# A change to a kernel

A Trainium2 kernel in raw Bass. Each change is traced through the code before it is run; then its result is given, and at the end why.

## The inputs

From the reference program:

~~~python
D_MODEL = 1024
BATCH = 1
SEQ = 512
DEPTH = 1
MIX_WIDTH = D_MODEL
SSM_WIDTH = MIX_WIDTH // 2
ATTN_WIDTH = MIX_WIDTH - SSM_WIDTH
SSM_GROUP = 16
SSM_GROUPS = SSM_WIDTH // SSM_GROUP
SSM_STATE = 64
HEAD_DIM = 64
N_HEADS = ATTN_WIDTH // HEAD_DIM
IDX_HEADS = 8
IDX_DIM = 64
TOPK_MAX = 256
QBLOCK = 32
NUM_BUCKETS = 32
MAX_DISTANCE = 128
EPS = 1e-6
DT_MIN = 1e-3
DT_MAX = 1e-1
SPLITS = (SSM_WIDTH, SSM_WIDTH, ATTN_WIDTH, ATTN_WIDTH, ATTN_WIDTH, ATTN_WIDTH,
          IDX_HEADS * IDX_DIM, IDX_DIM, IDX_HEADS)
IN_WIDTH = 2 * SSM_WIDTH + 4 * ATTN_WIDTH + IDX_HEADS * IDX_DIM + IDX_DIM + IDX_HEADS
RET_HEADS = 4
RET_DK = 128
RET_DV = 256
RET_CHUNK = 128
GLA_HEADS = 4
GLA_DK = 128
GLA_DV = 256
GLA_RANK = 16
GLA_TAU = 16.0
GLA_LOG_GATE_MIN = -1.0
GLA_CHUNK = 64
SWA_Q_HEADS = 16
SWA_KV_HEADS = 4
SWA_HEAD_DIM = 64
SWA_WINDOW = 128
N_BRANCH = 3
BRANCH_WIDTH = RET_HEADS * RET_DV
D_FF = -(-8 * D_MODEL // (3 * 256)) * 256
NORM_EPS = 1e-6
GN_EPS = 1e-5
def setup_inputs(seed=0):
    out = dict(first_inputs(seed))
    for name, value in second_inputs(seed + 1).items():
        if name != "x":
            out[name + "_2"] = value
    return out
def setup_inputs(seed=0):
    import zlib
    import numpy as np
    out = dict(_drawn_inputs(seed))
    spreads = {}
    factors = {'rel_bias': 2.826,
     'norm_g': 4.743,
     'b_ada': 7.967,
     'q_gain': 8.0,
     'k_gain': 8.0,
     'a_re': 64.0,
     'a_im': 64.0,
     'log_dt': 64.0,
     'b_re': 64.0,
     'b_im': 64.0,
     'c_re': 64.0,
     'c_im': 64.0,
     'b_glu': 64.0,
     'ret_norm_b_2': 18.232,
     'attn_sinks_2': 51.139,
     'norm_mix_post_2': 4.848,
     'ret_norm_w_2': 7.289,
     'gla_w_alpha2_2': 3.169,
     'gla_b_alpha_2': 8.0,
     'gla_norm_w_2': 6.835,
     'norm_ffn_pre_2': 3.573,
     'norm_ffn_post_2': 4.953}
    for name, (base, spread) in spreads.items():
        noise = np.random.default_rng([zlib.crc32(name.encode()), seed]).standard_normal(out[name].shape)
        drawn = base * np.exp(spread * noise) if base else spread * noise
        out[name] = __import__('jax').numpy.asarray(drawn.astype(out[name].dtype))
    for name, factor in factors.items():
        out[name] = (out[name] * factor).astype(out[name].dtype)
    return out
~~~

## The kernel

This version passes the check below. Parts that the changes do not touch are left out, as marked.

~~~python
from contextlib import ExitStack
import numpy as np
import concourse.bass as bass
from concourse import mybir
P = 128
SEQ = 512
D = 1024
KT = D // P
TT = SEQ // P
WC = 256
EPS_RMS = 1e-6
EPS_GN = 1e-5
GROUPS, GCH, NSTATE = 32, 16, 64
PAIRS = GROUPS // 2
STEPS = 8
CHUNKS = SEQ // STEPS
HEADS = 8
TOPK = 128
# ... lines 19 to 24 stand in the diff
GLA_CHUNK = 64
TURN = 6.283185
ROUNDER = 12582912.0
VEC_SIZES = [("c", 8), ("norm_g", 8), ("b_ada", 24), ("q_gain", 1), ("k_gain", 1), ("b_glu", 4),
             ("norm_mix_pre", 8), ("norm_mix_post", 8), ("ret_w", 8), ("ret_b", 8), ("gla_b", 4),
             ("gla_w", 8), ("norm_ffn_pre", 8), ("norm_ffn_post", 8), ("sinks", 16)]
VEC = {}
_at = 0
for _name, _n in VEC_SIZES:
    VEC[_name] = (_at, _at + _n)
    _at += _n
VECS = _at
def _cols(name, c0, n, kt=KT, row0=0):
    return [(name, row0, kt, [(c0 + i * WC, WC)]) for i in range(n // WC)]
KV2 = 7184
def swa_heads(m):
    return 8 * (m // 4) + m % 4, 8 * (m // 4) + 4 + m % 4
STAGES = [
    ("ada_shift_scale", [t for i in range(4) for c in (0, 1024) for t in _cols("w_ada", c + i * WC, WC)]),
# ... lines 44 to 61 left out
    ("merge2", [t for p in range(4) for t in _cols("w_in2", 9744 + p * WC, WC)
                + _cols("w_branch2", p * WC, WC)]),
# ... lines 64 to 68 left out
    ("merge0", [t for p in range(4) for t in _cols("w_in2", 7696 + p * WC, WC)
                + _cols("w_branch0", p * WC, WC)]),
    ("gla_g", _cols("w_in2", 5120, 1024)),
    ("merge1", [t for p in range(4) for t in _cols("w_in2", 8720 + p * WC, WC)
                + _cols("w_branch1", p * WC, WC)]),
    ("out2", _cols("w_out2", 0, 1024)),
    ("ffn_up", [t for p in range(D_FF // WC) for t in _cols("w_gate", p * WC, WC)
                + _cols("w_up", p * WC, WC)]),
    ("ffn_down", [("w_down", k * D, min(KT, FT - k * KT), [(c * WC, WC)])
# ... lines 78 to 82 left out
RAW_SLOTS = 3
# ... lines 84 to 98 left out
class Group:
    def __init__(self, index, kts, split0):
        self.g = index
# ... lines 102 to 122 left out
def hybrid_blocks(nc, wstream, xT, vecs, consts, head_rows, onehot, rel_bias, ssm_vec, ssm_b, ssm_c, d_skip,
# ... lines 124 to 126 left out
    G, STREAM = plan()
    SPLIT_TILES = sum(kind == "split" for kind, _, _ in STREAM)
    SPLIT_AT = [i for i, (kind, _, _) in enumerate(STREAM) if kind == "split"]
# ... lines 130 to 134 left out
    with ctx:
# ... lines 136 to 145 left out
        def sem(name):
            return ctx.enter_context(nc.semaphore(name))
# ... lines 148 to 165 left out
        (w_raw,), (w_lo,) = views([("room_w", [P, RAW_SLOTS, KT, WC], f32)],
                                  [("w_raw", [P, RAW_SLOTS, KT, WC], f32)], [("w_lo", [P, RAW_SLOTS, KT, WC], f32r)])
        w_hi = sb("w_hi", [P, 2, KT, WC], f32r)
# ... lines 169 to 179 left out
        (h_hi, h_lo, win_re, win_im, bb_re, bb_im, b_re, b_im, c_re, c_im, sv, pw_re, pw_im, tmp, btab, mrow, grow, silu_g, silu_w,
# ... lines 181 to 184 left out
         gq, gk, gv, kdT, ebl, ga, al2, rst, la, lb, eb, kd, am, st, mo, w_wide, g_hi, g_lo) = placed(
            (H0, "h_hi", [P, KT, SEQ], f32r), (H0 + 16 * K, "h_lo", [P, KT, SEQ], f32r),
            (F0 + 16 * K, "win_re", [P, PAIRS, P], f32), (F0 + 24 * K, "win_im", [P, PAIRS, P], f32),
            *[(F0 + 82 * K + i * K, n, [P, PAIRS, GCH], f32)
              for i, n in enumerate(("bb_re", "bb_im", "b_re", "b_im", "c_re", "c_im"))],
# ... lines 190 to 197 left out
            *[(X0 + 4 * K * i, n, [P, PAIRS, CHUNKS], f32) for i, n in enumerate(("xa", "xb", "ga_", "gb_"))],
# ... lines 199 to 215 left out
            (F0 + 68 * K, "svd", [P, TT, WC], f32), (F0 + 72 * K, "lg", [P, 2, 4, 256], f32),
# ... lines 217 to 223 left out
            *[(F0 + (64 + 2 * i) * K, n, [GCH if n in ("ga", "al2") else P, SEQ], f32)
              for i, n in enumerate(("ga", "al2", "rst", "la", "lb", "eb", "kd"))],
            (F0 + 95 * K, "am", [P, TT, P], f32), (F0 + 88 * K, "st", [P, 7, 256], f32),
            (F0 + 32 * K, "mo", [P, KT, SEQ], f32), (F0 + 90 * K, "w_wide", [P, KT, WC], f32r),
# ... lines 228 to 231 left out
        raw_loaded = [sem(f"raw_loaded{i}") for i in range(RAW_SLOTS)]
        raw_used = sem("raw_used")
        w_high = sem("w_high")
        w_low = sem("w_low")
# ... lines 236 to 247 left out
        ki_copied, ki_doubled, wi_ready, wi_row, wi_psum, mod_row, gate_row = sem("ki_copied"), sem("ki_doubled"), sem("wi_ready"), sem("wi_row"), sem("wi_psum"), sem("mod_row"), sem("gate_row")
        az_ready, tanh_ready, tanh_used = sem("az_ready"), sem("tanh_ready"), sem("tanh_used")
        x_act, kr_psum, k_ready, heads_loaded = sem("x_act"), sem("kr_psum"), sem("k_ready"), sem("heads_loaded")
        silu_zero, c_ready, ada_done, mod_ready = sem("silu_zero"), sem("c_ready"), sem("ada_done"), sem("mod_ready")
        setup_trig, trig_ready = sem("setup_trig"), sem("trig_ready")
        turns_ready, rotation_ready = sem("turns_ready"), sem("rotation_ready")
        win_ready, wint_psum, wint_act, wint_dve = sem("win_ready"), sem("wint_psum"), sem("wint_act"), sem("wint_dve")
        cl_ready, strip_psum, strip_act, strip_dve = sem("cl_ready"), sem("strip_psum"), sem("strip_act"), sem("strip_dve")
        strip_ready, toep_zero, toep_loaded = sem("strip_ready"), sem("toep_zero"), sem("toep_loaded")
        bias_psum, bias_copied, bias_stored, bias_loaded = sem("bias_psum"), sem("bias_copied"), sem("bias_stored"), sem("bias_loaded")
        u_act, u_stored, ut_loaded = sem("u_act"), sem("u_stored"), sem("ut_loaded")
        x_psum, state_ready, y_psum, y_act, y_dve = sem("x_psum"), sem("state_ready"), sem("y_psum"), sem("y_act"), sem("y_dve")
        zt_psum, z_ready, sig_ready, sig_used = sem("zt_psum"), sem("z_ready"), sem("sig_ready"), sem("sig_used")
        copied_act, copied_dve = sem("copied_act"), sem("copied_dve")
        rel_psum, relu_ready, rel_used = sem("rel_psum"), sem("relu_ready"), sem("rel_used")
        lg_psum, lg_ready, p_exp, p_norm = sem("lg_psum"), sem("lg_ready"), sem("p_exp"), sem("p_norm")
        lg_read, pt_psum, pt_ready, pv_psum, pv_read = sem("lg_read"), sem("pt_psum"), sem("pt_ready"), sem("pv_psum"), sem("pv_read")
# ... lines 265 to 271 stand in the diff
        gkd_ready, gkdT_psum, gkdT_ready, gla_loaded = sem("gkd_ready"), sem("gkdT_psum"), sem("gkdT_ready"), sem("gla_loaded")
        kv_psum, kv_read = sem("kv_psum"), sem("kv_read")
        merged_ready, mo_ready, x2_ready, dn_ready = sem("merged_ready"), sem("mo_ready"), sem("x2_ready"), sem("dn_ready")
        end_done = sem("end_done")
        y_tile, out_ready, out_stored = sem("y_tile"), sem("out_ready"), sem("out_stored")
        block = ctx.enter_context(nc.Block())
        STATS = ["norm0", "q", "k", "norm1", "post1", "norm2", "post2"]
        sizes = {"norm0": 8, "q": 4, "k": 4, "norm1": 8, "norm2": 8, "post1": 8, "post2": 8}
        PRESUM = ("norm0", "norm1", "post1", "norm2", "post2")
        SQ0, ROOT = {}, {}
        for i, name in enumerate(STATS):
            SQ0[name] = sum(sizes[n] for n in STATS[:i])
            ROOT[name] = i
        def v(name, m):
            a, _ = VEC[name]
            return vec[:, a + m:a + m + 1]
# ... lines 288 to 307 left out
        def end_cols(t):
            return slice(t * HALF, t * HALF + HALF)
        def narrow(x):
            return x.rearrange("p k c -> p (k c)")[:, 0:KT * N_IDX].rearrange("p (k c) -> p k c", c=N_IDX)
        def w_low_of(sl):
            return w_lo[:, SPLIT_AT[sl] % RAW_SLOTS, :, :]
# ... lines 314 to 333 left out
        REL_BANKS = (5, 6, 7, 3)
        LG_BANKS, PT_BANKS, PV_BANK = (3, 4), (5, 6), 7
        SL_BANKS, ST_BANKS, SV_BANK = (3, 4), (5, 6), 7
        SC_BANKS, O_BANKS, KV_BANKS = (3, 4), (5, 6), (3, 4)
        GO_BANKS, GS_BANK, GZ_BANK = (6, 7), 5, 7
        TURN_BANK = 7
        by_token = sqb[:, :, :].rearrange("p a (t c) -> p (a t) c", c=256)
        nroot, nrstd = small[:, 8:8 + TT], small[:, 12:12 + TT]
        bn, mv = small[:, 0:24].rearrange("p (t c) -> p t c", c=6), small[:, 24:32].rearrange("p (t c) -> p t c", c=2)
        hroot, hrstd = small[:, 32:36], small[:, 36:40]
        def kv_tile(n):
            return bank[KV_BANKS[n % 2]][:, n // 2 % 2 * 256:n // 2 % 2 * 256 + 256]
        def swa_at(n):
            return n // 8, n // 2 % TT, n % 2
        def merge_step(j):
            i, half = j // 2, j % 2
            return i, half, 2 * (i // 2) + half
        def prob(i, qt):
            return (sgb, sqb)[i // 2 % 2][:, i % 2, 0:P * (qt + 1)]
        SIG, n_sig = {}, 0
        for name, n in (("glu", 4), ("merge2", 8), ("ret_g", 8), ("merge0", 8), ("gla_g", 8),
                        ("merge1", 8), ("ffn_up", FT)):
            SIG[name] = n_sig
            n_sig += n
        PT_END = [32 + sum(1 if swa_at(m)[1] == 0 else 2 for m in range(n + 1)) for n in range(16)]
# ... lines 359 to 366 stand in the diff
        RET_FILL = [(gr, half) for name in ("ret_q", "ret_k", "ret_v") for gr in G[name] for half in range(2)]
        MERGE_FILL = {n: [(gr, half) for gr in G[f"merge{n}"] for half in range(2)] for n in (0, 2)}
        @block.sync
        def _(sp):
            for t, src in ((vec[:, :], vecs), (oh[:, :], onehot), (rb[:, :], rel_bias), (dsk[:, :], d_skip)):
                sp.dma_start(t, src).then_inc(in_small, 16)
            sp.dma_start(sv[:, 0:3, :], ssm_vec).then_inc(in_ssm, 16)
            for i in range(4):
                sp.dma_start(xr[:, 2 * i:2 * i + 2, :], xT[:, 2 * i:2 * i + 2, :]).then_inc(in_x[i], 16)
            sp.dma_start(cst[:, :], consts).then_inc(in_cst, 16)
            for i, (kind, n, (_, _, kt, _)) in enumerate(STREAM):
                if i == 3:
                    for t, src in ((b_re[:, :, :], ssm_b[0]), (b_im[:, :, :], ssm_b[1])):
                        sp.dma_start(t, src).then_inc(in_b, 16)
                if i == 10:
                    for t, src in ((c_re[:, :, :], ssm_c[0]), (c_im[:, :, :], ssm_c[1])):
# ... lines 383 to 386 left out
                if i >= RAW_SLOTS:
                    was, k, _ = STREAM[i - RAW_SLOTS]
# ... lines 389 to 392 left out
                if i == 8:
                    sp.dma_start(narrow(w_raw[:, i % RAW_SLOTS]),
                                 wstream[i][:, 0:KT * N_IDX].rearrange("p (t c) -> p t c", c=N_IDX)
                                 ).then_inc(raw_loaded[i % RAW_SLOTS], 16)
                    continue
                sp.dma_start(w_raw[:, i % RAW_SLOTS, 0:kt, :],
                             wstream[i][:, 0:kt * WC].rearrange("p (t c) -> p t c", c=WC)
                             ).then_inc(raw_loaded[i % RAW_SLOTS], 16)
# ... lines 401 to 407 left out
        def _(pool):
# ... lines 409 to 423 left out
                pool.dma_start(bass.AP(u_dram, (STEPS - 1 - step) * GCH * GROUPS * CHUNKS,
                                       [[CHUNKS, P // GCH], [GROUPS * CHUNKS, GCH], [P // GCH * CHUNKS, 4], [1, CHUNKS]]),
                               uf[:, :, step, :]).then_inc(u_stored, 16)
            pool.wait_ge(u_stored, 16 * STEPS)
            pool.dma_start(ut[:, :, :].rearrange("p g k -> p (g k)"), u_dram.ap()).then_inc(ut_loaded, 16)
            pool.wait_ge(rel_used, 32)
            pool.dma_start(sgb[0:HEADS, 0, :], head_rows).then_inc(heads_loaded, 16)
            pool.wait_ge(strip_ready, 1)
            pool.wait_ge(toep_zero, 1)
            for s in range(STEPS):
                r = (STEPS - 1 - s) * GCH
                pool.dma_start(toep[r:r + GCH, :, s * GCH:P],
                               strip[:, :, 0:P - s * GCH]).then_inc(toep_loaded, 16)
            pool.wait_ge(state_ready, 1)
            pool.memset(silu_g[:, :, :], 0.0).then_inc(silu_zero, 1)
            pool.wait_ge(y_psum, 4)
# ... lines 440 to 445 stand in the diff
            pool.dma_start(x1_dram, xr[:, :, :].rearrange("p t n -> p (t n)")).then_inc(x1_stored, 16)
            pool.wait_ge(act_low, AT["y0"] + 8)
            pool.dma_start(rst[:, :], reset).then_inc(gla_loaded, 16)
            pool.dma_start(al2[:, :], alpha2).then_inc(gla_loaded, 16)
            pool.wait_ge(x1_stored, 16)
            pool.wait_ge(act_low, AT["merged"] + 8)
            pool.dma_start(xr[:, :, :].rearrange("p t n -> p (t n)"), x1_dram).then_inc(x1_back, 16)
            pool.wait_ge(x1_back, 16)
        @block.tensor
        def _(pe):
            def mm(out, lhsT, rhs, start, stop):
                return pe.matmul(out, lhsT, rhs, start=start, stop=stop)
            def gemm_half(gr, half, kind, hi, lo, k0=0, permuted=False, need=None, count=1, counts=None,
                          ready=act_low, fill=None, quarters=None):
                kt, s = gr.kts[0], gr.s
                bk = pbanks(gr)[half]
                if uses(gr, half):
                    pe.wait_ge(bank_free[bk], uses(gr, half))
                if quarters is None:
                    pe.wait_ge(w_low, s + 1)
                wh, wl = hi_of(s), w_low_of(s)
                if kind == "fm":
                    c = slice(half * P, half * P + P)
# ... lines 469 to 478 left out
                else:
                    for t in (2 * half, 2 * half + 1):
                        out = bank[bk][:, (t % 2) * WC:(t % 2) * WC + WC]
                        for k in range(kt):
                            a = k0 + k
                            if need is not None and t == 0:
                                pe.wait_ge(act_low, need + k + 1)
                            if permuted:
                                ah, al = (x[:, a, t:SEQ:4] for x in (hi, lo))
                            else:
                                ah, al = (x[:, a, t * P:t * P + P] for x in (hi, lo))
                            mm(out, ah, wh[:, k, :], k == 0, False)
                            mm(out, ah, wl[:, k, :], False, False)
                            ins = mm(out, al, wh[:, k, :], False, k == kt - 1)
                            if fill is not None and k % 4 == 3 and (t % 2 == 0 or k < 4):
                                fill(2 * (t % 2) + k // 4)
                ins.then_inc(group_done, count)
            def gemm_unit(gr, half, k, hi, lo):
                s = gr.s
                bk = pbanks(gr)[half]
# ... lines 499 to 504 stand in the diff
                mm(out, wh[:, k, c], hi[:, k, :], k == 0, False)
                mm(out, wh[:, k, c], lo[:, k, :], False, False)
                ins = mm(out, wl[:, k, c], hi[:, k, :], False, k == KT - 1)
                if k == KT - 1:
                    ins.then_inc(group_done, 1)
            def gemm(gr, kind, hi, lo, k0=0, permuted=False, need=None, between=None, counts=None):
                gemm_half(gr, 0, kind, hi, lo, k0, permuted, need, counts=counts)
                if between is not None:
                    between()
                gemm_half(gr, 1, kind, hi, lo, k0, permuted, need)
            def gemm_long(gr, hi, lo, need):
                b = pbanks(gr)
                for half in range(2):
                    pe.wait_ge(bank_free[b[half]], uses(gr, half))
                n_tiles, k_all, k_at = len(gr.kts), sum(gr.kts), 0
                for j, kt in enumerate(gr.kts):
                    s = gr.s + j
                    pe.wait_ge(w_low, s + 1)
                    wh, wl = hi_of(s), w_low_of(s)
                    for half in range(2):
                        c = slice(half * P, half * P + P)
# ... lines 526 to 541 left out
            def ada_groups(name, i, lhs, out):
                tile, raw = G[name][i]
                pe.wait_ge(raw_loaded[tile % RAW_SLOTS], 16 * (tile // RAW_SLOTS + 1))
                for k in range(KT):
                    rows = slice(k % 4 * 32, k % 4 * 32 + 32)
                    ins = mm(out[rows, :], lhs[:, k, :], w_raw[:, tile % RAW_SLOTS, k, :], k < 4, k >= 4)
# ... lines 548 to 566 left out
            def presummed(name):
                pe.wait_ge(root_ready, ROOT[name])
                pe.wait_ge(presum_ready, PRESUM.index(name) + 1)
# ... lines 570 to 594 left out
            for i in range(8):
                ada_groups("ada_shift_scale", i, silu_w, bank[4 + i // 2][:, i % 2 * WC:i % 2 * WC + WC])
# ... lines 597 to 614 left out
            pe.wait_ge(w_low, gr.s + 1)
            wh, wl = narrow(w_hi[:, gr.s % 2]), narrow(w_low_of(gr.s))
# ... lines 617 to 631 left out
            def input_turns(part):
                if part == 0:
                    pe.wait_ge(win_ready, 1)
                src = (win_re, win_im)[part]
                for b in range(4):
                    if part:
# ... lines 638 to 644 left out
            def relevance(i0, i1):
                for i in range(i0, i1):
                    qt, h = i // 8, i % 8
                    hp = slice((h % 2) * 64, (h % 2) * 64 + 64)
# ... lines 649 to 679 left out
            for w, gr in enumerate(G["q"]):
# ... lines 681 to 703 left out
            def output_strips():
                for i in range(4):
                    for part in range(2):
                        bb, cl = ((bb_re, cl_re), (bb_im, cl_im))[part]
                        for q in range(4):
                            for r in range(2):
                                rows = slice(64 * r, 64 * r + 64)
                                out = bank[5 + r][32 * q:32 * q + GCH, i * P:i * P + P]
                                ins = mm(out, bb[rows, 4 * q + i, :], cl[rows, 4 * q + i, 0:P], part == 0, part == 1)
# ... lines 713 to 736 left out
            for i in range(2):
                ada_groups("ada_gate", i, silu_g, bank[3][:, i * WC:i * WC + WC])
            pe.wait_ge(state_ready, 1)
            pe.wait_ge(toep_loaded, 16 * STEPS)
            for q in range(4):
                pe.wait_ge(k_ready, q + 1)
                for i in range(4):
                    j = 4 * q + i
                    outs = [bank[4 + q][64 * r:64 * r + 64, i * P:i * P + P] for r in range(2)]
                    for g, cl in ((ga_, cl_re), (gb_, cl_im)):
                        for r in range(2):
                            rows = slice(64 * r, 64 * r + 64)
# ... lines 749 to 753 left out
            ada_groups("ada_gate", 2, silu_g, bank[3][:, 0:WC])
# ... lines 755 to 763 left out
            ada_groups("ada_gate", 3, silu_g, bank[3][:, WC:2 * WC])
# ... lines 765 to 770 left out
            def logits(j):
# ... lines 772 to 774 left out
                for r in range(2):
                    rows = slice(64 * r, 64 * r + 64)
# ... lines 777 to 795 left out
                    for r in range(2):
                        c = (2 * p + r) * 64
                        ins = mm(bank[PV_BANK][64 * r:64 * r + 64, p * P:p * P + P], v32[:, s, c:c + 64],
                                 pT[:, r, s, :], s == 0, s == qt)
                        if s == qt:
                            ins.then_inc(pv_psum, 1)
            logits(0)
            gemm_half(*GATE_HALVES[0], "fm", h_hi, h_lo)
            unit = 0
            for j in range(16):
                if j + 1 < 16:
                    logits(j + 1)
                transposes(j)
                if j:
                    values(j - 1)
                for _ in range(GATE_UNITS[j]):
# ... lines 812 to 817 stand in the diff
            pe.wait_ge(pv_read, 4)
            gemm_half(G["swa_k"][0], 0, "fm", g_hi, g_lo, need=0, ready=gain_low)
            last_stats("norm1")
            gemm_half(G["swa_k"][0], 1, "fm", g_hi, g_lo)
            gemm(G["swa_q"][0], "fm", g_hi, g_lo)
            for w in range(1, 4):
                gemm(G["swa_q"][w], "fm", h_hi, h_lo, need=AT["norm1"] if w == 1 else None)
            gemm(G["swa_v"][0], "tm", h_hi, h_lo)
            pe.wait_ge(copied_act, 5)
            pe.wait_ge(copied_dve, 5)
            def swa_logits(n):
                p, qb, hf = swa_at(n)
                if n:
                    pe.wait_ge(lg_read, 32 + 4 * n)
                k0 = max(qb - 1, 0) * P
                w = (qb + 1) * P - k0
                for i in range(2):
                    for r in range(2):
                        rows = slice(64 * r, 64 * r + 64)
# ... lines 837 to 919 left out
            for w, gr in enumerate(G["ret_g"]):
# ... lines 921 to 935 left out
            for h, gr in enumerate(G["gla_v"]):
# ... lines 937 to 945 left out
            def chunk_states(h, n0, n1):
                for n in range(n0, n1):
                    pr = slice((n % 2) * 64, (n % 2) * 64 + 64)
# ... lines 949 to 957 left out
            for h in range(4):
# ... lines 959 to 969 left out
                for e in range(2):
# ... lines 971 to 973 left out
                    for n in range(max(4 * e, 1), 4 * e + 4):
                        rows = slice(n % 2 * 64, n % 2 * 64 + 64)
# ... lines 976 to 989 left out
            for i, gr in enumerate(G["merge1"]):
# ... lines 991 to 994 left out
            for w, gr in enumerate(G["out2"]):
# ... lines 996 to 1002 left out
            wide = [(gr, half, hi_of(gr.s), w_low_of(gr.s)) for gr, half in
                    ((G["ffn_up"][0], 0), (G["ffn_up"][0], 1), (G["ffn_up"][1], 0))]
            pe.wait_ge(w_low, G["ffn_up"][1].s + 1)
# ... lines 1006 to 1008 left out
            for k in range(KT):
                pe.wait_ge(act_low, AT["norm2"] + k + 1)
                for gr, half, wh, wl in wide:
                    out, c = bank[pbanks(gr)[half]][:, :], slice(half * P, half * P + P)
# ... lines 1013 to 1018 left out
            pe.wait_ge(presum_ready, PRESUM.index("norm2") + 1)
# ... lines 1020 to 1024 left out
            def end_stats(t):
                s0 = SQ0["post2"] + 6 + 2 * t
                pe.wait_ge(root_ready, ROOT["post2"] + t)
                pe.wait_ge(presum_ready, PRESUM.index("post2") + 1)
                if t:
                    pe.wait_ge(out_ready, KT)
                tiles = [(stat_bank("post2")[:, i:i + 1], slice(i * P, i * P + P)) for i in (2 * t, 2 * t + 1)]
                for i, (out, c) in enumerate(tiles):
                    mm(out, rstd[:, c], ones[:, 0:1], i == 0, False)
                for half in range(2):
                    pe.wait_ge(sq_ready, s0 + half + 1)
                    for i, (out, c) in enumerate(tiles):
# ... lines 1037 to 1042 left out
            for t in range(2):
                for half in range(2):
                    pe.wait_ge(bank_free[end_bank(t, half)], end_uses(t, half))
                for j, kt in enumerate(gr.kts):
                    wh, wl = hi_of(gr.s + j), w_low_of(gr.s + j)
                    pe.wait_ge(w_low, gr.s + j + 1)
                    for half in range(2):
                        c = slice(half * P, half * P + P)
# ... lines 1051 to 1064 left out
        def _(act):
# ... lines 1066 to 1071 left out
            def split_high(s):
                if s >= SPLIT_TILES:
                    return
                i = SPLIT_AT[s]
                kt = STREAM[i][2][2]
                act.wait_ge(raw_loaded[i % RAW_SLOTS], 16 * (i // RAW_SLOTS + 1))
                if s >= 2 and s not in WIDE:
                    act.wait_ge(*tile_used(s - 2))
                if s == 0:
                    act.copy(narrow(hi_of(s)), narrow(w_raw[:, i % RAW_SLOTS])).then_inc(w_high, 1)
                    return
                act.copy(hi_of(s)[:, 0:kt, :], w_raw[:, i % RAW_SLOTS, 0:kt, :]).then_inc(w_high, 1)
# ... lines 1084 to 1094 left out
            def root_of(name, n, e=0):
# ... lines 1096 to 1098 left out
                act.activation(root[:, :], stat_bank(name)[:, :], ACT.Sqrt, bias=eps[:, e:e + 1],
                               scale=1.0 / n).then_inc(root_ready, 1)
# ... lines 1101 to 1113 left out
            settle(act.activation(btab[:, 0:320], bank[4][0:HEADS, 0:320], ACT.Copy, scale=-1.0))
            act.activation(btab[:, 320:640], bank[5][0:HEADS, 0:320], ACT.Copy, scale=-1.0).then_inc(bias_copied, 1)
# ... lines 1116 to 1129 left out
            act.activation(nroot, bank[3][:, 0:TT], ACT.Sqrt, bias=eps[:, 0:1], scale=1.0 / D).then_inc(root_ready, 1)
            settle(act.activation(warm[:, :], eps[:, 0:1], ACT.Sin))
            modulation_row(0)
            def half_turn(x, turn):
                settle(act.activation(x, turn, ACT.Sin, scale=-0.5 * TURN))
            def sine(x):
                act.activation(x, x, ACT.Sin, scale=-TURN)
            def cosine(x):
                settle(act.activation(x, x, ACT.Square, scale=2.0 ** 0.5))
                return act.activation(x, x, ACT.Identity, scale=-1.0, bias=ones[:, 0:1])
# ... lines 1140 to 1150 left out
            def evacuate(gr, half, dst, scale=1.0):
                bk = pbanks(gr)[half]
                act.wait_ge(group_done, 2 * gr.g + half + 1)
                act.activation(dst, bank[bk][:, :], ACT.Copy, scale=scale).then_inc(bank_free[bk], 1)
                act.wait_ge(bank_free[bk], freed(gr, half))
            def evacuate_tm(gr, half, dst):
                bk = pbanks(gr)[half]
                act.wait_ge(group_done, 2 * gr.g + half + 1)
                act.copy(dst, bank[bk][:, :].rearrange("p (t c) -> p t c", c=WC)).then_inc(bank_free[bk], 1)
# ... lines 1160 to 1165 left out
            act.activation(sqb[64:64 + HEADS, 0, :], bank[bk[0]][64:64 + HEADS, :], ACT.Copy,
                           scale=float(HEADS) ** -0.5).then_inc(wi_row, 1)
# ... lines 1168 to 1171 left out
            for w, gr in enumerate(G["q_idx"]):
# ... lines 1173 to 1176 left out
            def input_turned(part):
                dst = (win_re, win_im)[part]
                for b in range(4):
                    act.wait_ge(wint_psum, 4 * part + b + 1)
                    act.copy(dst[:, 4 * b:4 * b + 4, :],
                             bank[4 + b][:, :].rearrange("p (i c) -> p i c", c=P)).then_inc(wint_act, 1)
            for w, gr in enumerate(G["ssm_u"]):
# ... lines 1184 to 1223 left out
            act.activation(toep[:, :, :], ones[:, 0:1, None].to_broadcast([P, GROUPS, P]), ACT.Copy, scale=0.0)\
# ... lines 1225 to 1227 left out
            act.activation(stat[:, 4, :], bank[4][:, 0:32], ACT.Sqrt, bias=eps[:, 0:1],
                           scale=1.0 / 64).then_inc(root_ready, 1)
# ... lines 1230 to 1232 left out
            for half in range(2):
                for i, (dst, bk) in enumerate(((ga_, 4 + half), (gb_, 6 + half))):
# ... lines 1235 to 1251 left out
            act.activation(stat[:, 0, :], bank[3][:, 0:32], ACT.Sqrt, bias=eps[:, 0:1],
                           scale=1.0 / 64).then_inc(root_ready, 1)
            for w, gr in enumerate(G["v"]):
                if w == 0:
                    evacuate_tm(gr, 0, v32[:, 0:2, 0:WC])
                    evacuate_tm(gr, 1, v32[:, 2:4, 0:WC])
# ... lines 1258 to 1260 left out
                for half in range(2):
# ... lines 1262 to 1264 left out
                    evacuate_tm(gr, half, v32[:, 2 * half:2 * half + 2, w * WC:(w + 1) * WC])
# ... lines 1266 to 1291 left out
            for w, gr in enumerate(G["glu"]):
# ... lines 1293 to 1302 left out
            def probabilities(i):
                qt = i // 8
                act.wait_ge(lg_ready, i + 1)
                act.activation(prob(i, qt), prob(i, qt), ACT.Exp, scale=-1.0,
                               bias=stat[:, 1, i:i + 1], accum_out=stat[:, 2, i:i + 1]).then_inc(p_exp, 1)
            def turned_copy(i):
                qt, r = i // 8, i % 2
                act.wait_ge(pt_psum, i + 1)
                if i >= 2:
                    act.wait_ge(pv_psum, i - 1)
                act.copy(pT[:, r, 0:qt + 1, :],
                         bank[PT_BANKS[r]][:, 0:P * (qt + 1)].rearrange("p (s c) -> p s c", c=P))\
                   .then_inc(pt_ready, 1)
            def gate_high(n, part):
                s = GATE_TILES[n].s
                i = SPLIT_AT[s]
                if part == 0:
                    act.wait_ge(raw_loaded[i % RAW_SLOTS], 16 * (i // RAW_SLOTS + 1))
                    act.wait_ge(*tile_used(s - 2))
                ks = slice(4 * part, 4 * part + 4)
# ... lines 1323 to 1328 stand in the diff
                act.wait_ge(group_done, 2 * gr.g + half + 1)
                settle(act.copy((az, sz)[n // 4][:, n % 4, :], bank[bk][:, :]))
                act.nop().then_inc(bank_free[bk], 1)
            def gate_silu(x, ms):
                for m in ms:
                    ins = act.activation(x[:, m, :], x[:, m, :], ACT.Silu)
                ins.then_inc(az_ready, 1)
            def gate_tanh(m):
                if m >= 2:
                    act.wait_ge(tanh_used, m - 1)
                act.activation((root, rstd)[m % 2][:, :], az[:, m, :], ACT.Tanh, scale=0.5).then_inc(tanh_ready, 1)
            def attn_kept(qt):
                act.wait_ge(pv_psum, 8 * qt + 8)
                act.copy(q32[:, :, qt * P:qt * P + P],
                         bank[PV_BANK][:, :].rearrange("p (c q) -> p c q", q=P)).then_inc(pv_read, 1)
            def attn_high(qt):
# ... lines 1345 to 1353 left out
            ahead(GATE_TILES[0])
# ... lines 1355 to 1382 left out
            for w, gr in enumerate(G["out1"]):
                ahead(gr)
                for m in (2 * w, 2 * w + 1):
                    act.wait_ge(x1_done, m + 1)
                    act.activation(g_hi[:, m, :], xr[:, m, :], ACT.Identity, scale=v("norm_mix_pre", m))\
# ... lines 1388 to 1396 left out
            def copies(name, dst, scale=1.0):
                for w, gr in enumerate(G[name]):
                    ahead(gr)
                    evacuate(gr, 0, dst[:, 2 * w, :], scale)
# ... lines 1401 to 1407 left out
            def gated(name, n, after={}):
                for w, gr in enumerate(G[name]):
# ... lines 1410 to 1457 left out
            def fill_copy(n):
# ... lines 1459 to 1461 left out
                else:
                    w = (n - 8) // 2
                    evacuate_tm(gr, half, rv[:, 2 * half:2 * half + 2, w * WC:(w + 1) * WC])
# ... lines 1465 to 1485 left out
            def head_kept(h, e):
                act.wait_ge(ot_psum, 2 * h + e + 1)
                act.activation(on[:, 2 * h + e, :], bank[TURN_BANK][:, :], ACT.Identity, scale=v("ret_w", 2 * h + e),
# ... lines 1489 to 1517 left out
            for h, gr in enumerate(G["gla_v"]):
# ... lines 1519 to 1521 left out
                settle(act.activation(lb[:, :], lb[:, :], ACT.Exp, scale=-1.0))
# ... lines 1523 to 1525 left out
                act.activation(la[:, :], lb[:, :], ACT.Exp, scale=-1.0).then_inc(gexp_ready, 1)
                evacuate_tm(gr, 0, gv[:, 0:2, h * WC:(h + 1) * WC])
# ... lines 1528 to 1531 left out
            for h in range(4):
# ... lines 1533 to 1540 left out
                act.activation(hroot[:, :, None], bn[:, :, 0:1], ACT.Sqrt, bias=eps[:, 0:1], scale=1.0 / 256)\
                   .then_inc(hroot_ready, 1)
                merge_gate(0, 4 * h + 2)
                for e in range(2):
                    act.wait_ge(ot_psum, 8 + 2 * h + e + 1)
                    act.activation(on[:, 2 * h + e, :], bank[GO_BANKS[e]][:, :], ACT.Identity,
                                   scale=v("gla_w", 2 * h + e)).then_inc(on_ready, 1)
            gated("gla_g", 1)
            for i, gr in enumerate(G["merge1"]):
# ... lines 1550 to 1558 left out
            for w, gr in enumerate(G["out2"]):
# ... lines 1560 to 1574 left out
            act.activation(nroot, stat_bank("post1")[:, 0:TT], ACT.Sqrt, bias=eps[:, 0:1], scale=1.0 / D)\
               .then_inc(root_ready, 1)
            act.wait_ge(group_done, done("out2", 3))
            for m in range(KT):
                act.wait_ge(x2_ready, m + 1)
                act.activation(h_hi[:, m, :], xr[:, m, :], ACT.Identity, scale=v("norm_ffn_pre", m)).then_inc(act_high, 1)
# ... lines 1581 to 1583 left out
            for i, gr in enumerate(G["ffn_up"]):
                if i == 0 or i > 2:
                    ahead(G["ffn_up"][max(i, 2)])
                if i % 2 == 0:
                    for half in range(2):
                        m = i + half
                        act.wait_ge(gate_ready, m + 1)
# ... lines 1591 to 1595 left out
            for w, gr in enumerate(G["ffn_down"]):
# ... lines 1597 to 1606 left out
            for t in range(2):
# ... lines 1608 to 1614 left out
                act.activation(nroot[:, 2 * t:2 * t + 2], stat_bank("post2")[:, 2 * t:2 * t + 2], ACT.Sqrt,
                               bias=eps[:, 0:1], scale=1.0 / D).then_inc(root_ready, 1)
        @block.vector
        def _(dve):
# ... lines 1619 to 1655 left out
            def split_low(s):
                if s >= SPLIT_TILES:
                    return
                i = SPLIT_AT[s]
                kt = STREAM[i][2][2]
                dve.wait_ge(w_high, s + 1)
                if s == 0:
                    dve.tensor_tensor(narrow(w_low_of(s)), narrow(w_raw[:, i % RAW_SLOTS]),
                                      narrow(hi_of(s)).bitcast(f32), ALU.subtract).then_inc(w_low, 1)
                    return
                dve.tensor_tensor(w_low_of(s)[:, 0:kt, :], w_raw[:, i % RAW_SLOTS, 0:kt, :],
                                  hi_of(s)[:, 0:kt, :].bitcast(f32), ALU.subtract).then_inc(w_low, 1)
            def split_low_part(s, part):
                i = SPLIT_AT[s]
                if part == 0:
                    dve.wait_ge(w_high, s + 1)
                ks = slice(2 * part, 2 * part + 2)
                ins = dve.tensor_tensor(w_low_of(s)[:, ks, :], w_raw[:, i % RAW_SLOTS, ks, :],
                                        hi_of(s)[:, ks, :].bitcast(f32), ALU.subtract)
                if part == 3:
                    ins.then_inc(w_low, 1)
# ... lines 1677 to 1776 left out
            def input_rows(half):
                js = slice(8 * half, 8 * half + 8)
# ... lines 1779 to 1786 left out
            def output_rows(q0, q1):
                n = STEPS + 1
                for q in range(q0, q1):
                    js = slice(4 * q, 4 * q + 4)
# ... lines 1791 to 1821 left out
            for i in range(4):
                dve.wait_ge(ada_done, i + 1)
                pair = slice(2 * i, 2 * i + 2)
# ... lines 1825 to 1844 left out
            for part in range(4):
                ks = slice(2 * part, 2 * part + 2)
                dve.tensor_tensor(w_low_of(1)[:, ks, :], w_raw[:, SPLIT_AT[1] % RAW_SLOTS, ks, :],
                                  hi_of(1)[:, ks, :].bitcast(f32), ALU.subtract).then_inc(first_low, 1)
            dve.wait_ge(first_low, 4)
            dve.nop().then_inc(w_low, 1)
# ... lines 1851 to 1869 left out
            def select_keys(n):
                nonlocal rounds
                for _ in range(n):
                    qt = 1 + rounds // (TOPK // 8)
                    if qt >= TT:
                        return
                    s = score[:, qt, 0:P * (qt + 1)]
                    settle(dve.max(m8, s))
                    settle(dve.match_replace(s, m8, s, NEG_TAKEN))
                    rounds += 1
                    if rounds % (TOPK // 8) == 0:
                        ts(s, s, NEG_BETWEEN, -NEG_LOGIT, ALU.is_ge, ALU.mult)
            dve.wait_ge(bias_stored, 16)
            for i in range(32):
# ... lines 1884 to 1898 left out
                if i > 16 and (i % 2 or i < 25):
                    select_keys(1)
            ts(score[:, 0, 0:P], causal, NEG_BETWEEN / 2, -NEG_LOGIT, ALU.is_lt, ALU.mult)
            stt(qg[:, :], v("q_gain", 0), -0.125, v("k_gain", 0), ALU.mult, ALU.mult)
            select_keys(6)
# ... lines 1904 to 1907 left out
            def states(half, between=None):
                js = slice(8 * half, 8 * half + 8)
# ... lines 1910 to 1930 left out
            select_keys(2)
            split_low(9)
            dve.wait_ge(strip_act, 8)
            diag = flat[0:GCH, 0:GROUPS * GCH].rearrange("p (g c) -> p g c", c=GCH)
            tt(diag, ident[0:GCH, None, 0:GCH].to_broadcast([GCH, GROUPS, GCH]),
               dsk[:, :, None].to_broadcast([GCH, GROUPS, GCH]), ALU.mult)
            dve.tensor_tensor(strip[:, :, 0:GCH], strip[:, :, 0:GCH], diag, ALU.add).then_inc(strip_ready, 1)
            dve.wait_ge(strip_ready, 1)
            states(1, between=lambda: split_low(10))
            settle(dve.memset(ga_[:, :, 0:1], 0.0))
            dve.memset(gb_[:, :, 0:1], 0.0).then_inc(state_ready, 1)
            select_keys(3)
            dve.wait_ge(root_ready, ROOT["k"] + 1)
            dve.reciprocal(stat[:, 0, :], stat[:, 0, :]).then_inc(rstd_ready, 1)
            select_keys(8)
            for c in range(4):
                dve.wait_ge(kr_psum, c + 1)
                dve.scalar_tensor_tensor(out=k32[:, c, :], in0=k32[:, c, :], scalar=qg[:, 0:1], in1=bank[4 + c][:, :],
                                         op0=ALU.mult, op1=ALU.mult).then_inc(k_ready, 1)
# ... lines 1950 to 1956 stand in the diff
                dve.wait_ge(z_ready, m // 2 * 2 + 2)
                dve.nop().then_inc(act_val, 1)
                low(AT["z"] + m, y_lo[:, 4 + m, :], y_hi[:, 4 + m, :], z32[:, m, :])
            for w, gr in enumerate(G["glu"]):
                ahead(gr)
                for half in range(2):
                    m = 2 * w + half
                    if m < 3:
                        select_keys(1)
                    if m == 1:
                        dve.wait_ge(ada_done, 6)
                        dve.tensor_tensor(modv[:, 16:24], bank[4][:, 0:8], vec[:, a0 + 16:a0 + 24], ALU.add)\
                           .then_inc(mod_ready, 1)
                    dve.wait_ge(sig_ready, m + 1)
                    tt(z32[:, m, :], sgb[:, m % 2, :], z32[:, m, :], ALU.mult)
                    dve.nop().then_inc(sig_used, 1)
# ... lines 1973 to 1988 left out
            def gate_low(n, part):
                s = GATE_TILES[n].s
                i = SPLIT_AT[s]
                if part == 0:
                    dve.wait_ge(w_high, s + 1)
                ks = slice(2 * part, 2 * part + 2)
                ins = dve.tensor_tensor(w_low_of(s)[:, ks, :], w_raw[:, i % RAW_SLOTS, ks, :],
                                        w_hi[:, s % 2, ks, :].bitcast(f32), ALU.subtract)
                if part == 3:
                    ins.then_inc(w_low, 1)
            def by_tile(x):
                return x.rearrange("p (c q) -> p c q", q=P)
            def attn_gated(qt):
                rows = slice(qt * P, qt * P + P)
# ... lines 2003 to 2019 left out
            def attn_low(qt):
                rows, a = slice(qt * P, qt * P + P), y_attn(qt)
                low(a, y_lo[:, 4:8, rows], y_hi[:, 4:8, rows], by_tile(tval[:, a % 2, :]))
            def ssm_gated(m):
                dve.wait_ge(az_ready, 1 + m // 3)
                dve.tensor_tensor(new_val(y_ssm(m)), z32[:, m, :], sz[:, m, :], ALU.mult).then_inc(act_val, 1)
            def ssm_low(m):
                low(y_ssm(m), y_lo[:, m, :], y_hi[:, m, :])
            masked_logits(0)
            masked_logits(1)
            for j in range(16):
                i = 2 * j
                qt = i // 8
                dve.wait_ge(p_exp, i + 2)
                settle(dve.reciprocal(stat[:, 3, i:i + 2], stat[:, 2, i:i + 2]))
                for r in range(2):
                    dve.tensor_scalar(prob(i + r, qt), prob(i + r, qt), stat[:, 3, i + r:i + r + 1], None,
                                      ALU.mult).then_inc(p_norm, 1)
                if j + 1 < 16:
                    masked_logits(i + 2)
# ... lines 2040 to 2045 stand in the diff
                    attn_gated(0)
                    attn_gated(1)
                if j == 11:
                    attn_low(0)
                    attn_low(1)
                if j == 12:
                    attn_gated(2)
                if j == 13:
                    attn_low(2)
            for m in range(4):
                ssm_gated(m)
                if m:
                    ssm_low(m - 1)
            attn_gated(3)
            ssm_low(3)
            attn_low(3)
# ... lines 2062 to 2074 left out
            for w, gr in enumerate(G["out1"]):
# ... lines 2076 to 2114 left out
            def evacuate(gr, dst, scale=None):
                bk = pbanks(gr)[1]
                dve.wait_ge(group_done, 2 * gr.g + 2)
                if scale is None:
                    ins = dve.tensor_copy(dst, bank[bk][:, :])
                else:
                    ins = dve.tensor_scalar(dst, bank[bk][:, :], scale, None, ALU.mult)
                ins.then_inc(bank_free[bk], 1)
                dve.wait_ge(bank_free[bk], freed(gr, 1))
            def evacuate_tm(gr, dst):
                bk = pbanks(gr)[1]
                dve.wait_ge(group_done, 2 * gr.g + 2)
                dve.tensor_copy(dst, bank[bk][:, :].rearrange("p (t c) -> p t c", c=WC)).then_inc(bank_free[bk], 1)
                dve.wait_ge(bank_free[bk], freed(gr, 1))
            def copies(name, dst, signal=None, scale=None):
                for w, gr in enumerate(G[name]):
                    ahead(gr)
                    evacuate(gr, dst[:, 2 * w + 1, :], scale)
                    if signal is not None:
                        dve.nop().then_inc(signal, 1)
            def gated(name, n, on0):
                for w, gr in enumerate(G[name]):
# ... lines 2137 to 2202 left out
            def window_low(n):
                p, qb, hf = swa_at(n)
                m = 4 * p + 2 * hf
                rows = slice(qb * P, qb * P + P)
# ... lines 2207 to 2267 left out
            for h, gr in enumerate(G["gla_v"]):
# ... lines 2269 to 2286 left out
                evacuate_tm(gr, gv[:, 2:4, h * WC:(h + 1) * WC])
# ... lines 2288 to 2327 left out
            for w, gr in enumerate(G["out2"]):
# ... lines 2329 to 2374 left out
            for i, gr in enumerate(G["ffn_up"]):
                if i == 0 or i > 2:
                    ahead(G["ffn_up"][max(i, 2)])
                if i % 2 == 0:
                    for half in range(2):
                        bk = pbanks(gr)[half]
                        dve.wait_ge(group_done, 2 * gr.g + half + 1)
                        dve.tensor_tensor(sgb[:, half, :], bank[bk][:, :], rstd[:, :], ALU.mult).then_inc(gate_ready, 1)
                        dve.wait_ge(gate_ready, i + half + 1)
# ... lines 2384 to 2399 left out
            for w, gr in enumerate(G["ffn_down"]):
# ... lines 2401 to 2438 left out
def lay_out(inputs):
# ... lines 2440 to 2453 left out
    ws = np.zeros((len(TILES), P, KT, WC), np.float32)
    for i, (name, row0, kt, cols) in enumerate(TILES):
# ... lines 2456 to 2459 left out
    index_tile = [i for i, (name, _, _, cols) in enumerate(TILES) if sum(n for _, n in cols) == N_IDX][0]
    packed = ws[index_tile, :, :, 0:N_IDX].reshape(P, KT * N_IDX).copy()
    ws[index_tile].reshape(P, KT * WC)[:, 0:KT * N_IDX] = packed
# ... lines 2463 to 2478 left out
    return {
        "wstream": ws.reshape(len(TILES), P, KT * WC),
# ... lines 2481 to 2498 left out
~~~

## The check

Each version is built for the chip and then run in the instruction-level simulator with its race detector on. The run must end, and the outputs must be finite and agree with the reference within bounds. A version can fail by a data race, a semaphore race, a deadlock, NaN or inf, wrong values, a read of memory that it has not written, or a refusal by the build. The simulator fills memory that was never written with NaN and refuses most reads of bytes that still belong to an earlier tile.

## Change 1, to the kernel above

~~~diff
--- before.py
+++ after.py
@@ -19,6 +19,7 @@
 BUCKET_STARTS = [0, 1, 2, 3, 4, 5, 6, 7, 8, 9, 10, 11, 12, 13, 14, 15, 16, 19, 21, 24, 27, 31, 35,
                  40, 46, 52, 59, 67, 77, 87, 99, 113]
 BIAS_LEN = 640
+NEGATED = (2, 3, 4)
 D_FF = 2816
 FT = D_FF // P
 NEG_MASKED, NEG_TAKEN, NEG_BETWEEN, NEG_LOGIT = -2e38, -3e38, -2.5e38, -1e30
@@ -265,7 +266,8 @@
         gain_high, gain_low = sem("gain_high"), sem("gain_low")
         x_reload, x1_done, x1_stored, x1_back = sem("x_reload"), sem("x1_done"), sem("x1_stored"), sem("x1_back")
         sc_psum, a_ready, o_psum, o_copied = sem("sc_psum"), sem("a_ready"), sem("o_psum"), sem("o_copied")
-        gate_ready = sem("gate_ready")
+        gate_ready, gate_negated = sem("gate_ready"), sem("gate_negated")
+        gate_summed = [sem(f"gate_summed{j}") for j in range(len(NEGATED))]
         on_ready, dec_loaded = sem("on_ready"), sem("dec_loaded")
         hst_ready, hroot_ready, ot_ready, ot_psum = sem("hst_ready"), sem("hroot_ready"), sem("ot_ready"), sem("ot_psum")
         gz_psum, gz_ready, gsp_ready, gb_ready, gexp_ready = sem("gz_psum"), sem("gz_ready"), sem("gsp_ready"), sem("gb_ready"), sem("gexp_ready")
@@ -359,8 +361,8 @@
         GATE_HALVES = [(gr, half) for name in ("attn_z", "ssm_z") for gr in G[name] for half in range(2)]
         GATE_TILES = G["attn_z"] + G["ssm_z"] + G["out1"][:1]
         GATE_HIGH = {2: (2, 0), 3: (2, 1), 6: (3, 0), 7: (3, 1), 11: (4, 0), 12: (4, 1)}
-        GATE_LOW = {0: ((1, 0), (1, 1)), 1: ((1, 2), (1, 3)), 4: ((2, 0), (2, 1)), 5: ((2, 2), (2, 3)),
-                    8: ((3, 0), (3, 1)), 9: ((3, 2), (3, 3)), 13: ((4, 0), (4, 1)), 14: ((4, 2), (4, 3))}
+        GATE_LOW = {0: ((1, 0), (1, 1)), 1: ((1, 2), (1, 3))}
+        SELECTED = (2, 4, 5, 6, 8, 9)
         GATE_UNITS = [4] * 8 + [3] * 8
         GATE_DONE = {0: 0, 2: 1, 4: 2, 6: 3, 8: 4, 11: 5, 14: 6, 15: 7}
         GATE_FINISHED = {2: 0, 3: 1, 6: 2, 7: 3}
@@ -440,6 +442,14 @@
             pool.dma_start(bias[:, :, :], bass.AP(
                 bias_rows, P - 1, [[HEADS * BIAS_LEN - 1, P], [BIAS_LEN, HEADS], [1, SEQ]])
                            ).then_inc(bias_loaded, 16)
+            for j, n in enumerate(NEGATED):
+                i = SPLIT_AT[GATE_TILES[n].s]
+                for part in range(2):
+                    ks = slice(4 * part, 4 * part + 4)
+                    pool.wait_ge(gate_negated, 2 * j + part + 1)
+                    pool.dma_start(w_lo[:, i % RAW_SLOTS, ks, :],
+                                   wstream[i].rearrange("p (t c) -> p t c", c=WC)[:, ks, :],
+                                   accum_op=ALU.add).then_inc(gate_summed[j], 16)
             pool.wait_ge(act_low, AT["y"] + 8)
             pool.dma_start(dec[:, :, :], decay).then_inc(dec_loaded, 16)
             pool.wait_ge(x1_done, KT)
@@ -499,6 +509,8 @@
                 if k == 0:
                     pe.wait_ge(bank_free[bk], uses(gr, half))
                     pe.wait_ge(w_low, s + 1)
+                    if gr in GATE_TILES and GATE_TILES.index(gr) in NEGATED:
+                        pe.wait_ge(gate_summed[NEGATED.index(GATE_TILES.index(gr))], 32)
                 wh, wl = hi_of(s), w_low_of(s)
                 c = slice(half * P, half * P + P)
                 out = bank[bk][:, :]
@@ -812,6 +824,7 @@
                     gemm_unit(*GATE_HALVES[1 + unit // KT], unit % KT, h_hi, h_lo)
                     unit += 1
             values(15)
+            pe.wait_ge(gate_summed[-1], 32)
             for w, gr in enumerate(G["out1"]):
                 gemm(gr, "fm", y_hi, y_lo, need=AT["y"] if w == 0 else None, counts=(4, 5, 6, 7, 8, 8, 8, 8),
                      between=(lambda: presummed("norm1")) if w == 3 else None)
@@ -1323,6 +1336,8 @@
                 ins = act.copy(w_hi[:, s % 2, ks, :], w_raw[:, i % RAW_SLOTS, ks, :])
                 if part == 1:
                     ins.then_inc(w_high, 1)
+                act.activation(w_low_of(s)[:, ks, :], w_raw[:, i % RAW_SLOTS, ks, :], ACT.Copy, scale=-1.0)\
+                   .then_inc(gate_negated, 1)
             def gate_half(n):
                 gr, half = GATE_HALVES[n]
                 bk = pbanks(gr)[half]
@@ -1950,7 +1965,7 @@
                 if c < 3:
                     select_keys(1)
             dve.wait_ge(k_ready, 4)
-            select_keys(11)
+            select_keys(11 - len(SELECTED))
             split_low(G["glu"][0].s)
             dve.wait_ge(zt_psum, 4)
             for m in range(4):
@@ -2040,6 +2055,10 @@
                     masked_logits(i + 3)
                 for part in GATE_LOW.get(j, ()):
                     gate_low(*part)
+                if j == 2:
+                    dve.nop().then_inc(w_low, len(NEGATED))
+                if j in SELECTED:
+                    select_keys(1)
                 if j in GATE_FINISHED:
                     gate_finished(GATE_FINISHED[j])
                 if j == 10:
~~~

### Trace

1. The diff, in order:
   - `NEGATED = (2, 3, 4)` is a constant.
   - Semaphores `gate_negated` and `gate_summed[0..2]` are added.
   - `GATE_LOW` keeps only j=0 and j=1 (tile 1). `SELECTED` has six entries.
   - Pool gets six accumulating DMAs from `wstream[i]` into `w_lo[:, i % RAW_SLOTS, ks, :]`, after the bias load.
   - `gemm_unit` waits `gate_summed[...]` for 32 on tiles 2 and 3, and `out1` waits `gate_summed[-1]` for 32.
   - `gate_high` gains an ACT write of `w_low_of(s)` with scale -1 and `gate_negated`.
   - The DVE's `select_keys(11)` becomes 5, with six more rounds inside the 16-trip loop.
   - At j=2 a DVE nop adds 3 to `w_low`.

2. Arithmetic. `views` places `w_raw` (f32) and `w_lo` (f32r) over one room, `room_w`, and both are indexed by `SPLIT_AT[..] % RAW_SLOTS`. So the activation is in place: raw becomes -raw rounded to f32r. `w_hi` is the f32r copy of the same raw, and rounding is symmetric in sign, so the slot holds -hi. The DMA then adds raw from `wstream`, giving raw - hi, which is what `gate_low` computed. Would a DVE read now see the overwritten raw? `gate_low` for tiles 2 to 4 is gone from `GATE_LOW`, and the copy into `w_hi` precedes the negation on ACT for the same `ks`. No other value is drawn from the old raw. The value closes.

3. Is the DMA legal? It is issued from `pool`, and the Trainium skill's DMA page ties both accumulate and cast to the GpSimd path; an f32r destination counts as a cast. The destination [128, 4, 256] lies in one slot, partition on dim 0. The source is `wstream[i]`, [128, 2048], split by c=256 into [128, 8, 256], then `ks`: [128, 4, 256]. The shapes agree. The page also warns that accumulates beside another access of the same bytes lose writes. The two parts are disjoint (k 0..3 and 4..7) and each names an element once. Whether accumulate and an f32r destination combine in one DMA is not stated; this is a residual risk.

4. Order of the accumulate after the negation. `pool.wait_ge(gate_negated, 2 * j + part + 1)`: tile 2 needs 1 and 2, tile 3 needs 3 and 4, tile 4 needs 5 and 6. The only producer is `gate_high`, called by `GATE_HIGH` as (2,0), (2,1), (3,0), (3,1), (4,0), (4,1) at j=2, 3, 6, 7, 11, 12. The increments ride on the activations themselves, all on one engine, so each value names exactly one part. The slot was loaded beforehand: part 0 waits `raw_loaded`. Closed.

5. Completion to PE. Each `gate_summed[j]` receives 16 + 16, and PE waits for the full 32. The skill's hazard of two DMAs sharing a semaphore bites only intermediate values, and none is awaited. `w_hi` is also needed: formerly `w_low` implied `w_high`. Now 32 implies `gate_negated` of part 1, and that activation follows both copies on ACT. For tile 4, `pe.wait_ge(gate_summed[-1], 32)` stands before the `out1` loop. Tile 0 uses `gemm_half` or units and tile 1 uses units; both keep `w_low` from the DVE, so neither needs a sum.

6. Does the early `w_low` += 3 release anyone too soon? After `gate_low(1, 3)` at j=1, `w_low` equals s1+1; at j=2 it becomes s1+4, that is s4+1. PE's waits for tiles 2, 3 and 4 pass at once and are guarded by step 5. Can the nop overtake `gate_low(1, 3)`, letting PE pass its s1+1 early? The PSUM page warns that a nop is only sequencer-ordered. At j=2, before the nop, stands `settle(dve.reciprocal(...))`, later in the same strict FIFO than `gate_low(1, 3)`; the way `settle` is used marks it as a wait for completion. So tile 1 is complete by then. The later `split_low` for out1[1] adds 1 and meets s5+1: the count stays consecutive.

7. Reload of the slots. The `sp` wait at `i >= RAW_SLOTS` is partly left out. Since `w_lo` already shared the room in the passing version, its waiting has to cover PE's reads of `w_lo`; were it on `w_low`, the early grant would matter, but no printed line shows that. With release by PE's use, the accumulate is ordered before PE's read and thereby before the reload.

8. Deadlock, with numbers. Units: 4 per trip for j=0..7, then 3 per trip, 32+24=56 = 7 halves after the first. Tile 0 ends at j=1, tile 1 takes units 8..23 (j=2..5), tile 2 units 24..39 (j=6..10), tile 3 units 40..55 (j=10..15). ACT's tile 2 part 0 waits `tile_used` of tile 0 (PE j=1), so its sum can arrive before PE j=6. Tile 3 at j=6 waits tile 1, finished at PE j=5. Tile 4 at j=11 waits tile 2, finished at PE j=10. PE's tile 3 start at j=10 needs ACT j=7. No cycle.
   Pool next waits `act_low` for `AT["y"] + 8`, which comes after `out1`'s inputs are made; nothing it issues after the six DMAs is shown to be needed before j=12. `dec` and `x1` are later.

9. Selection. Printed calls: the loop of 32 gives 17..24 (8) plus 25, 27, 29, 31 (4) = 12; then 6, 2, 3, 8, 3, 11 and `glu` 3 sum to 48, exactly 3 tiles x 16 rounds. After the change 5 replaces 11, so `rounds` is 42 when the attention loop begins; trips 2, 4, 5, 6, 8, 9 bring 43..48. Rounds 33..48 belong to qt=3, and round 48 also runs the final `ts`. First reader: `masked_logits(24)`, called as i+2 at j=11. Selection ends at j=9. qt=2 ended at round 32, before the loop. Is `m8` still free then? Its placement is left out; `score[:, 3]` has to live past j=11 anyway.

10. Forecast. No printed line gives a race, a cycle or an unwritten read. The riskiest new access is the DMA accumulating into `w_lo` while PE reads that slot; it is closed by `pe.wait_ge(gate_summed[...], 32)` on one side and `gate_negated` on the other. What remains is the f32r accumulate, `m8`'s place and the left-out reload wait. A pass is the likelier result.

Verdict before the run: it passes the check (chance of passing: 75 in 100).

### Result

The version passed the check. It also gave the right result on a Trainium2 chip.

## Why change 1 passed

A near version failed with a semaphore race:

~~~text
SemaphoreRace: Pool (I-397) increments semaphore 218:gate_summed from 32 to 48 and is not ordered after PE (I-1943)'s wait for it >= 32, which can be met by Pool (I-393) (incremented it to 16), Pool (I-395) (incremented it to 32) and also by Pool (I-395) (incremented it to 32) and this update: on hardware the wait may pass after either.
~~~

From that version to this one:

~~~diff
--- before.py
+++ after.py
@@ -20,4 +20,5 @@
                  40, 46, 52, 59, 67, 77, 87, 99, 113]
 BIAS_LEN = 640
+NEGATED = (2, 3, 4)
 D_FF = 2816
 FT = D_FF // P
@@ -266,5 +267,6 @@
         x_reload, x1_done, x1_stored, x1_back = sem("x_reload"), sem("x1_done"), sem("x1_stored"), sem("x1_back")
         sc_psum, a_ready, o_psum, o_copied = sem("sc_psum"), sem("a_ready"), sem("o_psum"), sem("o_copied")
-        gate_ready, gate_negated, gate_summed = sem("gate_ready"), sem("gate_negated"), sem("gate_summed")
+        gate_ready, gate_negated = sem("gate_ready"), sem("gate_negated")
+        gate_summed = [sem(f"gate_summed{j}") for j in range(len(NEGATED))]
         on_ready, dec_loaded = sem("on_ready"), sem("dec_loaded")
         hst_ready, hroot_ready, ot_ready, ot_psum = sem("hst_ready"), sem("hroot_ready"), sem("ot_ready"), sem("ot_psum")
@@ -351,5 +353,4 @@
         def prob(i, qt):
             return (sgb, sqb)[i // 2 % 2][:, i % 2, 0:P * (qt + 1)]
-        NEGATED = (2, 3, 4)
         SIG, n_sig = {}, 0
         for name, n in (("glu", 4), ("merge2", 8), ("ret_g", 8), ("merge0", 8), ("gla_g", 8),
@@ -449,5 +450,5 @@
                     pool.dma_start(w_lo[:, i % RAW_SLOTS, ks, :],
                                    wstream[i].rearrange("p (t c) -> p t c", c=WC)[:, ks, :],
-                                   accum_op=ALU.add).then_inc(gate_summed, 16)
+                                   accum_op=ALU.add).then_inc(gate_summed[j], 16)
             pool.wait_ge(act_low, AT["y"] + 8)
             pool.dma_start(dec[:, :, :], decay).then_inc(dec_loaded, 16)
@@ -510,5 +511,5 @@
                     pe.wait_ge(w_low, s + 1)
                     if gr in GATE_TILES and GATE_TILES.index(gr) in NEGATED:
-                        pe.wait_ge(gate_summed, 32 * (NEGATED.index(GATE_TILES.index(gr)) + 1))
+                        pe.wait_ge(gate_summed[NEGATED.index(GATE_TILES.index(gr))], 32)
                 wh, wl = hi_of(s), w_low_of(s)
                 c = slice(half * P, half * P + P)
@@ -824,5 +825,5 @@
                     unit += 1
             values(15)
-            pe.wait_ge(gate_summed, 32 * len(NEGATED))
+            pe.wait_ge(gate_summed[-1], 32)
             for w, gr in enumerate(G["out1"]):
                 gemm(gr, "fm", y_hi, y_lo, need=AT["y"] if w == 0 else None, counts=(4, 5, 6, 7, 8, 8, 8, 8),
~~~

The weakest point is PE reading `w_lo` for tiles 2 to 4 while Pool's accumulating DMAs may still be landing. The early `dve.nop().then_inc(w_low, len(NEGATED))` lets PE's `w_low` waits pass, so only `gate_summed` guards those bytes.

In the near version all six DMAs raised one `gate_summed`, and PE waited for 32, 64 and 96. The message says the wait for 32 can be met by I-393 and I-395, or by I-395 and I-397, which takes the count from 32 to 48. Likely I-393 and I-395 are tile 2's two parts and I-397 is tile 3's first. That DMA needs `gate_negated` at 3, from `gate_high(3, 0)` at j=6. `gate_high` there waits for the slot's load and for `tile_used(s - 2)`, which is tile 1, whose units end at j=5, while PE reaches tile 2's wait at unit 24, j=6. So no printed line orders I-397 after the wait, nor after the increments of I-393 and I-395 that the wait counts, which agrees with the message, and 32 would not prove I-393 landed.

With `gate_summed[j]` each semaphore gets exactly 16 + 16, so 32 needs both parts of that tile. The rule is in the message and in the Trainium skill's DMA page: DMAs in flight that share a semaphore can fill each other's count. On the input side, `pool.wait_ge(gate_negated, 2 * j + part + 1)` orders each sum after its negation.

The trace in hindsight. Step 5 decided it: 16 + 16 per semaphore and a wait for the full 32. Step 8's unit ranges (8..23, 24..39, 40..55) and step 9's totals (48 before; 42, then 43 to 48 by j=9) recount correctly.

Step 4's "only producer" and the trips of `gate_high` rest partly on left-out calls, step 6 on the unprinted `settle`, step 7 on the left-out reload wait, and step 9 left the place of `m8` open. The pass settles these for the simulator. It also settles step 3's doubt: the build accepts an accumulating DMA into an f32r destination. The chip run gave the right result separately. The near version on a chip: not run.

To carry over. When several DMAs that may be in flight together feed separate waits, check that each waited value equals the full total of its own semaphore, or that something orders the later DMAs' increments after the wait or after the increments that the wait counts.
